# Loading and splitting the first two projection weight blocks (`OWN`) in four K-quarters, interleaved with the modulation blocks

A Trainium2 kernel in raw Bass, reviewed for correctness before it was run.

## The reference

~~~python
import jax, jax.numpy as jnp
from jax import lax
import numpy as np
D_MODEL = 1024
BATCH = 1
SEQ = 256
DEPTH = 1
GRID_W = 64
CTX_LEN = 256
EPS = 1e-6
GROUP_DIM = 64
CONV_GROUPS = 4
CONV_W = CONV_GROUPS * GROUP_DIM
CONV_K = 3
SGU_GROUPS = 4
SGU_W = SGU_GROUPS * GROUP_DIM
CHUNK = 128
NA_HEADS = 8
NA_HEAD_DIM = GROUP_DIM
NA_W = NA_HEADS * NA_HEAD_DIM
NA_KH = 8
NA_KW = 16
MIX_W = CONV_W + SGU_W + NA_W
IN_W = 3 * CONV_W + 2 * SGU_W + 3 * NA_W
PEER_HEADS = 8
PEER_NKEYS = 128
PEER_N = PEER_NKEYS * PEER_NKEYS
PEER_DKEY = 256
PEER_TOPK = 16
TOKEN_BLOCK = 128
kernel_name = "hybrid_conv_sgu_natten_peer_dit"
def rmsnorm(x, g):
    xf = x.astype(jnp.float32)
    y = xf * lax.rsqrt(jnp.mean(xf * xf, axis=-1, keepdims=True) + EPS)
    return (y * g.astype(jnp.float32)).astype(x.dtype)
def group_rmsnorm(y, g, groups):
    shp = y.shape
    y = rmsnorm(y.reshape(*shp[:-1], groups, shp[-1] // groups), g.reshape(groups, -1))
    return y.reshape(shp)
def split_proj(p):
    a = p[..., :3 * CONV_W]
    s = p[..., 3 * CONV_W:3 * CONV_W + 2 * SGU_W]
    qkv = p[..., 3 * CONV_W + 2 * SGU_W:]
    return a, s, qkv
def to_heads(qkv):
    b, t, _ = qkv.shape
    q, k, v = jnp.split(qkv, 3, axis=-1)
    return (q.reshape(b, t, NA_HEADS, NA_HEAD_DIM), k.reshape(b, t, NA_HEADS, NA_HEAD_DIM),
            v.reshape(b, t, NA_HEADS, NA_HEAD_DIM))
def short_conv_mixer(p, w):
    gate_b, gate_c, xin = jnp.split(p, 3, axis=-1)
    z = jnp.pad(gate_c * xin, ((0, 0), (1, 1), (0, 0)))
    conv = z[:, :-2] * w[0] + z[:, 1:-1] * w[1] + z[:, 2:] * w[2]
    return gate_b * conv
def spatial_gating_mixer(p, w_s, b_s, g_v):
    b, t, _ = p.shape
    u, v = jnp.split(jax.nn.gelu(p), 2, axis=-1)
    v = group_rmsnorm(v, g_v, SGU_GROUPS)
    v = v.reshape(b, t // CHUNK, CHUNK, SGU_GROUPS, GROUP_DIM)
    mixed = jnp.einsum('gpq,bnqgc->bnpgc', w_s, v) + b_s.T[None, None, :, :, None]
    return u * mixed.reshape(b, t, SGU_W)
def neighbourhood_attention(q, k, v, kc, vc, rpb):
    b, t, h, dh = q.shape
    rows = t // GRID_W
    kh = min(NA_KH, rows)
    scale = dh ** -0.5
    qg = q.reshape(b, rows, GRID_W, h, dh)
    kg = k.reshape(b, rows, GRID_W, h, dh)
    vg = v.reshape(b, rows, GRID_W, h, dh)
    cols = jnp.arange(GRID_W)
    col_start = jnp.clip(cols - NA_KW // 2, 0, GRID_W - NA_KW)
    col_idx = col_start[:, None] + jnp.arange(NA_KW)[None, :]
    rpb_c = rpb[:, :, col_idx - cols[:, None] + (NA_KW - 1)]
    def row_step(r):
        rs = jnp.clip(r - kh // 2, 0, rows - kh)
        q_r = lax.dynamic_index_in_dim(qg, r, axis=1, keepdims=False)
        k_n = lax.dynamic_slice_in_dim(kg, rs, kh, axis=1)[:, :, col_idx]
        v_n = lax.dynamic_slice_in_dim(vg, rs, kh, axis=1)[:, :, col_idx]
        bias = rpb_c[:, rs + jnp.arange(kh) - r + (NA_KH - 1)]
        s_loc = jnp.einsum('bqhd,biqjhd->bhqij', q_r, k_n) * scale
        s_loc = s_loc + jnp.transpose(bias, (0, 2, 1, 3))[None]
        s_ctx = jnp.einsum('bqhd,bkhd->bhqk', q_r, kc) * scale
        s = jnp.concatenate([s_loc.reshape(b, h, GRID_W, kh * NA_KW), s_ctx], axis=-1)
        pr = jax.nn.softmax(s.astype(jnp.float32), axis=-1).astype(v.dtype)
        p_loc = pr[..., :kh * NA_KW].reshape(b, h, GRID_W, kh, NA_KW)
        p_ctx = pr[..., kh * NA_KW:]
        return (jnp.einsum('bhqij,biqjhd->bqhd', p_loc, v_n)
                + jnp.einsum('bhqk,bkhd->bqhd', p_ctx, vc))
    out = lax.map(row_step, jnp.arange(rows))
    return jnp.transpose(out, (1, 0, 2, 3, 4)).reshape(b, t, h * dh)
def context_attention(qc, kc, vc):
    s = jnp.einsum('bqhd,bkhd->bhqk', qc, kc) * (NA_HEAD_DIM ** -0.5)
    pr = jax.nn.softmax(s.astype(jnp.float32), axis=-1).astype(vc.dtype)
    return jnp.einsum('bhqk,bkhd->bqhd', pr, vc).reshape(qc.shape[0], qc.shape[1], NA_W)
def merge_heads(y_conv, y_sgu, y_na, out_norm_g, w_out):
    y = jnp.concatenate([y_conv, y_sgu, y_na], axis=-1)
    return group_rmsnorm(y, out_norm_g, MIX_W // GROUP_DIM) @ w_out
def peer_ffn(h, w_q, sub_keys, u_tab, v_tab):
    n, d = h.shape
    blocks = h.reshape(n // TOKEN_BLOCK, TOKEN_BLOCK, d)
    def block_step(hb):
        q = (hb @ w_q).reshape(TOKEN_BLOCK, PEER_HEADS, 2, PEER_DKEY // 2)
        s = jnp.einsum('thpd,hpkd->thpk', q, sub_keys).astype(jnp.float32)
        top_s, top_i = lax.top_k(s, PEER_TOPK)
        cand_s = (top_s[:, :, 0, :, None] + top_s[:, :, 1, None, :]).reshape(TOKEN_BLOCK, PEER_HEADS, -1)
        cand_i = (top_i[:, :, 0, :, None] * PEER_NKEYS + top_i[:, :, 1, None, :]).reshape(TOKEN_BLOCK, PEER_HEADS, -1)
        best_s, best_pos = lax.top_k(cand_s, PEER_TOPK)
        expert = jnp.take_along_axis(cand_i, best_pos, axis=-1)
        g = jax.nn.softmax(best_s, axis=-1)
        act = jax.nn.gelu(jnp.einsum('thkd,td->thk', u_tab[expert], hb))
        wgt = g.astype(act.dtype) * act
        return jnp.einsum('thk,thkd->td', wgt, v_tab[expert])
    return lax.map(block_step, blocks).reshape(n, d)
def setup_inputs(seed: int = 0) -> dict:
    key = jax.random.key(seed)
    ks = jax.random.split(key, 21)
    D = D_MODEL
    def nrm(k, shape, s):
        return jax.random.normal(k, shape, jnp.float32) * s
    return {
        "x": nrm(ks[0], (BATCH, SEQ, D), 1.0),
        "c": nrm(ks[1], (BATCH, D), 1.0),
        "ctx": nrm(ks[2], (BATCH, CTX_LEN, D), 1.0),
        "c_ctx": nrm(ks[3], (D,), 1.0),
        "ada_w": nrm(ks[4], (DEPTH, D, 6 * D), 0.5 * D ** -0.5),
        "ada_b": nrm(ks[5], (DEPTH, 6 * D), 0.02),
        "norm1_g": 1.0 + nrm(ks[6], (DEPTH, D), 0.05),
        "w_in": nrm(ks[7], (DEPTH, D, IN_W), D ** -0.5),
        "conv_w": nrm(ks[8], (DEPTH, CONV_K, CONV_W), CONV_K ** -0.5),
        "sgu_w": nrm(ks[9], (DEPTH, SGU_GROUPS, CHUNK, CHUNK), CHUNK ** -0.5),
        "sgu_b": 1.0 + nrm(ks[10], (DEPTH, SGU_GROUPS, CHUNK), 0.1),
        "sgu_norm_g": 1.0 + nrm(ks[11], (DEPTH, SGU_W), 0.05),
        "na_rpb": nrm(ks[12], (DEPTH, NA_HEADS, 2 * NA_KH - 1, 2 * NA_KW - 1), 0.2),
        "out_norm_g": 1.0 + nrm(ks[13], (DEPTH, MIX_W), 0.05),
        "w_out": nrm(ks[14], (DEPTH, MIX_W, D), MIX_W ** -0.5),
        "norm2_g": 1.0 + nrm(ks[15], (DEPTH, D), 0.05),
        "peer_wq": nrm(ks[16], (DEPTH, D, PEER_HEADS * PEER_DKEY), D ** -0.5),
        "peer_subkeys": nrm(ks[17], (DEPTH, PEER_HEADS, 2, PEER_NKEYS, PEER_DKEY // 2), (PEER_DKEY // 2) ** -0.5),
        "peer_u": nrm(ks[18], (DEPTH, PEER_N, D), D ** -0.5),
        "peer_v": nrm(ks[19], (DEPTH, PEER_N, D), 0.5),
        "final_norm_g": 1.0 + nrm(ks[20], (D,), 0.05),
    }
def reference(x, c, ctx, c_ctx, ada_w, ada_b, norm1_g, w_in, conv_w, sgu_w, sgu_b, sgu_norm_g,
              na_rpb, out_norm_g, w_out, norm2_g, peer_wq, peer_subkeys, peer_u, peer_v,
              final_norm_g):
    b, t, d = x.shape
    xc = ctx
    for l in range(DEPTH):
        last = l == DEPTH - 1
        sh1, sc1, g1, sh2, sc2, g2 = jnp.split((jax.nn.silu(c) @ ada_w[l] + ada_b[l])[:, None, :], 6, axis=-1)
        csh1, csc1, cg1, csh2, csc2, cg2 = jnp.split(jax.nn.silu(c_ctx) @ ada_w[l] + ada_b[l], 6, axis=-1)
        h = rmsnorm(x, norm1_g[l]) * (1.0 + sc1) + sh1
        hc = rmsnorm(xc, norm1_g[l]) * (1.0 + csc1) + csh1
        a_l, s_l, qkv_l = split_proj(h @ w_in[l])
        a_c, s_c, qkv_c = split_proj(hc @ w_in[l])
        q, k, v = to_heads(qkv_l)
        qc, kc, vc = to_heads(qkv_c)
        y = merge_heads(short_conv_mixer(a_l, conv_w[l]),
                        spatial_gating_mixer(s_l, sgu_w[l], sgu_b[l], sgu_norm_g[l]),
                        neighbourhood_attention(q, k, v, kc, vc, na_rpb[l]),
                        out_norm_g[l], w_out[l])
        x = x + g1 * y
        h2 = rmsnorm(x, norm2_g[l]) * (1.0 + sc2) + sh2
        if last:
            x = x + g2 * peer_ffn(h2.reshape(-1, d), peer_wq[l], peer_subkeys[l], peer_u[l], peer_v[l]).reshape(x.shape)
        else:
            yc = merge_heads(short_conv_mixer(a_c, conv_w[l]),
                             spatial_gating_mixer(s_c, sgu_w[l], sgu_b[l], sgu_norm_g[l]),
                             context_attention(qc, kc, vc),
                             out_norm_g[l], w_out[l])
            xc = xc + cg1 * yc
            hc2 = rmsnorm(xc, norm2_g[l]) * (1.0 + csc2) + csh2
            f = peer_ffn(jnp.concatenate([h2.reshape(-1, d), hc2.reshape(-1, d)], axis=0),
                         peer_wq[l], peer_subkeys[l], peer_u[l], peer_v[l])
            n_lat = b * t
            x = x + g2 * f[:n_lat].reshape(x.shape)
            xc = xc + cg2 * f[n_lat:].reshape(xc.shape)
    return rmsnorm(x, final_norm_g)
_drawn_inputs = setup_inputs
def setup_inputs(seed=0):
    import zlib
    import numpy as np
    out = dict(_drawn_inputs(seed))
    spreads = {}
    factors = {'sgu_b': 4.66, 'sgu_norm_g': 6.662, 'na_rpb': 4.662, 'out_norm_g': 2.932, 'norm2_g': 2.743}
    for name, (base, spread) in spreads.items():
        noise = np.random.default_rng([zlib.crc32(name.encode()), seed]).standard_normal(out[name].shape)
        drawn = base * np.exp(spread * noise) if base else spread * noise
        out[name] = __import__('jax').numpy.asarray(drawn.astype(out[name].dtype))
    for name, factor in factors.items():
        out[name] = (out[name] * factor).astype(out[name].dtype)
    return out
~~~

## The kernel before

This version passed the check below.

Parts that the change does not touch are left out, as marked.

~~~python
from contextlib import ExitStack
import concourse.bass as bass
from concourse import mybir
F32 = mybir.dt.float32
F32R = mybir.dt.float32r
U32 = mybir.dt.uint32
ALU = mybir.AluOpType
ACT = mybir.ActivationFunctionType
AX = mybir.AxisListType
P = 128
D = 1024
KD = D // P
T = 256
TB = T // P
CTX = 256
KEYS = T + CTX
HEADS, HD = 8, 64
CONV_T = 2
SGU_G = 4
EPS = 1e-6
PH = 8
NK = 128
TOPK = 16
LISTS = 2 * PH
BLK = 256
RING = 4
SIDE = 2
NEG = -1.0e30
LOWEST = -3.0e38
SLOTS = 8
BANKS = 4
CHUNKS = NK
GT = 4
SUB = 32
SUBS = 3
ND = T - SUB * SUBS
ND1 = ND - P
ROWS = PH // 4 * TOPK
DOTS = SUBS * ROWS
GROUPS = ND // GT
MERGE = CHUNKS - GROUPS
A_AT = 8192
SCRATCH = (24576 - A_AT) // ND
EXP_AT = 56
TURN_AT = 72
EARLY = 32
GATHER = 4
WIDE_GATHER = 8
LATE = GROUPS - 1
OUT_BANKS = ((4, 3), (5, 3), (6, 2))
assert A_AT + CHUNKS * ND <= 28672 and EXP_AT < TURN_AT < MERGE
COL_C = 0
COL_ADA_B = COL_C + 2 * KD
COL_N1 = COL_ADA_B + 6 * KD
COL_N2 = COL_N1 + KD
COL_OG = COL_N2 + KD
COL_CONV = COL_OG + KD
COLS = COL_CONV + 3 * CONV_T
SH1, SC1, G1, SH2, SC2, G2 = range(6)
W_IN_BLOCKS = 11
OWN = (("w_in", 4), ("w_in", 3))
ASIDE = ("ada", 4 * G2)
def schedule():
    steps = [("x_squares", 0)]
    behind = []
    splits = []
    def ada(b):
        steps.append(("ada", b))
        behind.append(b)
    def turn():
        if behind:
            b = behind.pop(0)
            steps.append(("spread" if b // 4 == G2 else "column", b))
    for i in range(4):
        ada(4 * SC1 + i)
        if i == 0:
            steps.append(("stat1", 0))
        if i == 1:
            steps.append(("in_part", 0))
        ada(4 * SH1 + i)
        turn()
        turn()
        if i == 0:
            steps += [("split", n) for n in range(len(OWN))]
        steps.append(("scaled_h", i))
        if i >= 2:
            steps.append(("in_part", i - 1))
    steps += [("split", len(OWN)), ("in_part", 3)]
    later = [4 * s + b for s in (G1, SH2, SC2) for b in range(4)]
    for b in (4, 3, 1, 2, 0, 5, 6, 7, 8, 9, 10):
        steps.append(("w_in", b))
        splits.append(("w_in", b))
        if b == 3:
            steps.append(("ctx_squares", 0))
        if b == 4:
            steps.append(("split", len(OWN) + 1))
        elif b != 3 and len(splits) + 1 < W_IN_BLOCKS:
            steps.append(("split", len(splits) + 1))
        turn()
        turn()
        if b == 0:
            steps.append(("gating", 0))
        if b == 9:
            steps += [("squares", 0), ("squares", 1)]
        if b in (7, 8):
            ada(later.pop(0))
        if b not in (3, 4, 10):
            ada(later.pop(0))
        if b == 2:
            steps.append(("stat1", 1))
        if b == 0:
            steps.append(("context", 0))
        if b == 9:
            steps += [("group", 0), ("group", 1)] + [("quarter", q) for q in range(4)]
    splits += [("w_out", b) for b in range(4)]
    pairs = HEADS * TB // 2
# ... lines 117 to 141 left out
    steps += [("squares", 3), ("out_part", 2), ("yn", 2), ("group", 3), ("out_part", 3), ("yn", 3)]
    steps += [("split", q0), ("split", q0 + 1), ("split", q0 + 2), ("w_out", 0), ("stat2", 0), ("x1_turned", 0)]
    steps += [("weight_rest", q0 + 1), ("weight_rest", q0 + 2)]
    ada(4 * G2)
    ada(4 * G2 + 1)
    splits += [("w_q", b) for b in range(PH)]
    for b in range(PH):
        steps.append(("w_q", b))
        turn()
        if b == 0:
            steps.append(("split", q0 + 3))
        if b == 0:
            steps.append(("keys", 0))
        if b == 0:
            steps.append(("split", q0 + 4))
        elif b >= 3 and b < 6:
            steps.append(("split", q0 + b + 2))
        if b >= 2:
            steps.append(("keys", b - 1))
        if b == 3:
            steps += [("rows_turned", n) for n in range(2)]
        if b in (4, 5):
            ada(4 * G2 + b - 2)
    turn()
    steps.append(("keys", PH - 1))
    return steps, splits
def blocks_of(steps):
    out = []
    for kind, b in steps:
        if kind == "w_out":
            out += [("w_out", n) for n in range(4)]
        elif kind in ("ada", "w_in", "w_q"):
            out.append((kind, b))
    out = [b for b in out if b not in OWN]
    for n, b in enumerate(OWN):
        out.insert(2 + n, b)
    waiting = [("ada", 4 * G2 + 1)]
    out = [b for b in out if b not in waiting and b != ASIDE]
    out_first = out.index(("w_out", 0))
    early = out[:out_first]
    side = [("ada", 4 * s + b) for s in (G1, SH2, SC2) for b in range(4)][:10]
    first_side = early.index(side[0]) - RING + 0.5
    asked = {}
    for n, b in enumerate(early):
        mine = [m for m in early[:n] if m not in OWN and (m in side) == (b in side)]
        depth = SIDE if b in side else RING
        if b in OWN or len(mine) < depth:
            asked[b] = first_side if b in side else -1
        else:
            asked[b] = early.index(mine[-depth])
    early = sorted(early, key=lambda b: asked[b])
    out = early + out[out_first:]
    at = out.index(("w_q", RING - 1)) + 1
    out[at:at] = waiting
    out.insert(out.index(("w_q", 0)), ASIDE)
    first = out.index(("w_q", 0))
    second = [b for b in out[first:] if b not in waiting]
    return out, [[b for b in out if b not in second + side and b not in OWN and b != ASIDE], second, side]
LAST_TWO = (4 * SC2 + 2, 4 * SC2 + 3)
def row_slot(n):
    return n % GATHER if n < EARLY else (n - EARLY) % WIDE_GATHER
def row_pace(n):
    before_gates = DOTS - LATE
    if n < EARLY:
        return 10 + 6 * n // 5
    if n < before_gates:
        return row_pace(EARLY - 1) + (3 * (n - EARLY) + 3) // 2
    if n < before_gates + WIDE_GATHER:
        return row_pace(before_gates - 1) + n - before_gates + 1
    return None
def row_fill(n):
    return sum(row_slot(m) == row_slot(n) for m in range(n + 1))
def bank_uses(steps):
# ... lines 215 to 218 left out
    def ring(name, banks=(0, 1, 2, 3)):
        put(name, banks[turn[0] % len(banks)])
        turn[0] += 1
    sections = {SC1: 4, SH1: 5, G1: 6, SH2: 7, SC2: 6}
    for kind, n in steps:
        if kind == "stat1":
            put((kind, n), 7)
        elif kind == "w_in" and n >= 7:
            if n == 10:
                turn[0] = 0
# ... lines 229 to 236 left out
        elif kind == "w_in":
            ring((kind, n, 0))
        elif kind == "column" and n // 4 in (SC1, SH1):
            put(("mod_part", n), sections[n // 4])
        elif kind == "column" and n in LAST_TWO:
            if n == LAST_TWO[0]:
                put(("mod_last", 0), 1)
# ... lines 244 to 246 left out
        elif kind == "score_pair":
            for e in range(2):
                put(("scores", 2 * n + e), (4, 2)[n % 2] + e)
        elif kind == "turned_pair":
            for e in range(2):
# ... lines 252 to 256 left out
            put((kind, n), (2, 3, 0, 3)[n])
        elif kind == "out_part":
            if n in (0, 2):
                for m in (n, n + 1):
                    put(("w_out", m), 4 + m)
        elif kind == "w_out":
            pass
        elif kind == "stat2":
            put((kind, 0), 0)
        elif kind == "x1_turned":
            for j in range(4):
                put((kind, j), (1, 2, 3, 7)[j])
        elif kind in ("squares", "split", "weight_rest", "context", "ctx_squares", "yn", "yn_round", "yn_rest", "quarter", "scores", "scaled_h", "x_squares"):
            pass
        elif kind == "keys":
            put((kind, n), 4 + n % 4)
        elif kind == "ada" and n in (4 * G2, 4 * G2 + 1):
            put((kind, n), 4 + n % 2)
        elif kind == "ada" and n in LAST_TWO:
            put((kind, n), n % 2)
        else:
            if (kind, n) == ("w_q", 0):
                turn[0] = 0
            ring((kind, n))
    return place, used
def build(nc, x_t, ctx_t, cols, rows, sgu_gain, final_gain, constants, sgu_wt, bias_mask, ada_w, w_in,
# ... lines 283 to 285 left out
    place, used = bank_uses(steps)
    ring_of = {block: n for ring in rings for n, block in enumerate(ring)}
    sources = {"ada": ada_w, "w_in": w_in, "w_out": w_out, "w_q": w_q}
    v_rows = peer_v.rearrange("(a b) d -> a b d", b=NK)
    q0 = splits.index(("w_q", 0))
    def whole(n):
        return sum(kind != "w_out" for kind, _ in splits[:n + 1])
    def last_read(block_name):
# ... lines 294 to 297 left out
    with ExitStack() as stack:
        def sbuf(name, shape, dtype=F32):
            return stack.enter_context(nc.sbuf_tensor(name, shape, dtype))
        def sem(name):
            return stack.enter_context(nc.semaphore(name))
        bank = [stack.enter_context(nc.psum_tensor(f"bank{b}", [P, 512], F32)) for b in range(8)]
        with ExitStack() as views:
            def view(name, size, dtype=F32R):
                return views.enter_context(nc.sbuf_tensor(name, [P, size], dtype))
# ... lines 307 to 320 left out
        A = sbuf("A", [P, 32768])
# ... lines 322 to 329 left out
        H = part(KD * KEYS).rearrange("p (k t) -> p k t", k=KD)
        H_lo = h_low[:, :].rearrange("p (k t) -> p k t", k=KD)
        C0 = part(KD * CTX).rearrange("p (k t) -> p k t", k=KD)
        YR = part(KD * T).rearrange("p (k t) -> p k t", k=KD)
        YS = part(KD * T).rearrange("p (k t) -> p k t", k=KD)
        cv_at = at[0]
        CV = part(6 * T).rearrange("p (k t) -> p k t", k=6)
        Z = part(CONV_T * (T + 2)).rearrange("p (k t) -> p k t", k=CONV_T)
        SU = part(2 * T).rearrange("p (k t) -> p k t", k=2)
        SV = part(TB * BLK).rearrange("p (b c) -> p b c", b=TB)
        Q = part(4 * T).rearrange("p (k t) -> p k t", k=4)
        K = part(4 * KEYS).rearrange("p (k t) -> p k t", k=4)
        V = part(4 * 512).rearrange("p (c n) -> p c n", c=4)
        PR = part(3 * KEYS).rearrange("p (b n) -> p b n", b=3)
        PT = part(3 * KEYS).rearrange("p (b c n) -> p b c n", b=3, c=4)
# ... lines 345 to 348 left out
        SVS = PT[:, 0, :, :].rearrange("p c n -> p (c n)").rearrange("p (b c) -> p b c", b=TB)
        sgb_row = PR[0:1, 0:2, :]
        g2_row = A[0:1, 12288:12288 + D]
        WR = part(RING * KD * BLK, 24576).rearrange("p (s k n) -> p s k n", s=RING, k=KD)
# ... lines 353 to 357 left out
        SQ = part(KD * KEYS, 15364).rearrange("p (k t) -> p k t", k=KD)
        YN = A[:, 2048:4096].rearrange("p (k t) -> p k t", k=KD)
        H2 = A[:, 4096:6144].rearrange("p (k t) -> p k t", k=KD)
        SK = A[:, 6144:8192].rearrange("p (l n) -> p l n", l=LISTS)
        QP = A[:, 8192:12288].rearrange("p (l t) -> p l t", l=LISTS)
        S = A[:, 28672:32768].rearrange("p (b l n) -> p b l n", b=TB, l=LISTS)
        BIG = A[:, 24576:26624]
        PICK = A[:, 24576:25600]
# ... lines 366 to 380 left out
        BM = bias[:, :, :].rearrange("p s d -> p (s d)").rearrange("p (h b n) -> p h b n", h=HEADS, b=TB)
# ... lines 382 to 397 left out
        OT = A[:, A_AT:A_AT + KD * ND].rearrange("p (m t) -> p m t", t=ND)
# ... lines 399 to 440 left out
        eps = sbuf("eps", [P, 1])
        gms = sbuf("gms", [P, 3, TB * SGU_G])
        nmax = sbuf("nmax", [P, HEADS * TB])
        psum_ = sbuf("psum_", [P, HEADS * TB])
        pinv = sbuf("pinv", [P, HEADS * TB])
        top_v = sbuf("top_v", [P, TB, 2, TOPK])
        top_i = sbuf("top_i", [P, TB, 2, TOPK], U32)
        gsum = sbuf("gsum", [P, 2, TB * PH])
        fsum = sbuf("fsum", [P, 3, TB * 2])
        consts_in, x_in, ctx_in, cols_in, gating_in, bias_in, subkeys_in, g2_row_in = map(
            sem, ("consts_in", "x_in", "ctx_in", "cols_in", "gating_in", "bias_in", "subkeys_in", "g2_row_in"))
        own_split = sem("own_split")
        aside_full = sem("aside_full")
        own_full = [sem(f"own_full{n}") for n in range(len(OWN))]
        ring_full = [[sem(f"ring{r}_full{s}") for s in range((RING, RING, SIDE)[r])] for r in range(3)]
        bank_full = [sem(f"bank_full{b}") for b in range(8)]
        bank_free = [sem(f"bank_free{b}") for b in range(8)]
        dve_done = sem("dve_done")
        weight_rounded, weight_split, h_full, h_rounded, ctx_ready = map(
            sem, ("weight_rounded", "weight_split", "h_full", "h_rounded", "ctx_ready"))
        query_split = sem("query_split")
        quarter_rounded, quarter_split, first_quarter_split = map(
            sem, ("quarter_rounded", "quarter_split", "first_quarter_split"))
        yn_rounded, yn_split = sem("yn_rounded"), sem("yn_split")
        x_summed, ctx_squared, ctx_summed = map(sem, ("x_summed", "ctx_squared", "ctx_summed"))
# ... lines 466 to 504 left out
        def which(block_name):
            return [block_name in ring for ring in rings].index(True)
        def raw(block_name):
            if block_name in OWN:
                return own[:, OWN.index(block_name)]
            if block_name == ASIDE:
                return aside
            r = which(block_name)
            return (WR, WR2, side_raw)[r][:, ring_of[block_name] % (RING, RING, SIDE)[r]]
        def low(block_name):
            if block_name in OWN:
                return own_lo[:, OWN.index(block_name)]
            return (WR_lo, WR2_lo)[which(block_name)][:, ring_of[block_name] % RING]
        def landed(eng, block_name):
            if block_name in OWN:
                eng.wait_ge(own_full[OWN.index(block_name)], 16)
            elif block_name == ASIDE:
                eng.wait_ge(aside_full, 16)
            else:
                n, r = ring_of[block_name], which(block_name)
                depth = (RING, RING, SIDE)[r]
                eng.wait_ge(ring_full[r][n % depth], 16 * (n // depth + 1))
        @block.sync
        def _(sp):
            sp.dma_start(colv[:, :], cols).then_inc(cols_in, 16)
            sp.dma_start(X1, x_t).then_inc(x_in, 16)
            sp.dma_start(con[:, :], constants).then_inc(consts_in, 16)
            for n, (matrix, b) in enumerate(blocks):
                if (matrix, b) in OWN:
                    sp.dma_start(raw((matrix, b)), sources[matrix][b]).then_inc(own_full[OWN.index((matrix, b))], 16)
                elif (matrix, b) == ASIDE:
                    old = place[("w_in", W_IN_BLOCKS - 1, 1)]
                    sp.wait_ge(bank_full[old[0]], old[1] + 1)
                    sp.dma_start(aside, sources[matrix][b]).then_inc(aside_full, 16)
                else:
                    slot, r = ring_of[(matrix, b)], which((matrix, b))
                    depth = (RING, RING, SIDE)[r]
                    if slot >= depth:
                        old = place[last_read(rings[r][slot - depth])]
                        sp.wait_ge(bank_full[old[0]], old[1] + 1)
                    elif r == 1:
                        old = place[("attend", 3)]
                        sp.wait_ge(bank_full[old[0]], old[1] + 1)
                    sp.dma_start(raw((matrix, b)), sources[matrix][b]).then_inc(ring_full[r][slot % depth], 16)
                if n == 2 * RING + 2:
                    sp.dma_start(C0, ctx_t).then_inc(ctx_in, 16)
                if n == 2 * RING + 4:
                    sp.dma_start(sgb_row, rows[:, 0:2 * KEYS].rearrange("a (e n) -> a e n", e=2)).then_inc(gating_in, 16)
                    sp.dma_start(sg_gain, sgu_gain).then_inc(gating_in, 16)
                    sp.dma_start(swt, sgu_wt).then_inc(gating_in, 16)
                if (matrix, b) == ("w_q", PH - 1):
                    old, use = place[("w_q", 2)]
                    sp.wait_ge(bank_full[old], use + 1)
# ... lines 558 to 600 left out
        def _(pe):
# ... lines 602 to 604 left out
            def split_weights(block_name):
                n = splits.index(block_name)
                if n < q0 + 3:
                    pe.wait_ge(weight_split, whole(n) - len(OWN))
                else:
                    pe.wait_ge(query_split, n - q0 - 2)
# ... lines 611 to 618 left out
            def contract(o, lhs, rhs, ready=None):
# ... lines 620 to 623 left out
                return mm
            def ada(b):
                o = opened(pe, ("ada", b))
                w = weights(("ada", b))
                for k in range(KD):
                    q = slice(32 * (k % 4), 32 * (k % 4) + 32)
                    mm = pe.matmul(o[q, 0:BLK], csil[:, k, :], w[:, k, :], start=(k < 4), stop=(k >= 4),
                                   tile_position=(0, 32 * (k % 4)))
                mm.then_inc(fill_sem(("ada", b)), 1)
            ada_blocks = [b for kind, b in steps if kind == "ada"]
            def column(b):
# ... lines 635 to 686 left out
            def in_part(i):
                (tokens_hi, tokens_lo), (dims_hi, dims_lo) = ((weight_hi[n], low(b)) for n, b in enumerate(OWN))
                pe.wait_ge(own_split, len(OWN) * (i + 1))
                o = [opened(pe, b + (0,)) if i == 0 else bank[place[b + (0,)][0]] for b in OWN]
                for k in (2 * i, 2 * i + 1):
# ... lines 692 to 725 left out
            def score_pair(j):
# ... lines 727 to 734 left out
                for e in range(2):
                    pp = slice(HD * e, HD * e + HD)
                    pe.matmul(o[e][:, :], Q[pp, hp, tb * P:(tb + 1) * P], K[pp, hp, :], start=False, stop=True,
                              skip_group_check=True).then_inc(fill_sem(("scores", 2 * j + e)), 1)
            def turned_pair(j):
                for v in (2 * j, 2 * j + 1):
# ... lines 741 to 841 left out
            for kind, n in steps:
                if kind == "stat1":
# ... lines 844 to 846 left out
                    pe.matmul(o[:, 0:T], ones, SQ[:, 0, n * T:(n + 1) * T], start=True, stop=True)\
                      .then_inc(fill_sem((kind, n)), 1)
                elif kind == "ada":
                    if n == 4 * SC1:
                        pe.wait_ge(silu_ready, 1)
                    ada(n)
                elif kind == "column":
                    column(n)
# ... lines 855 to 858 left out
                elif (kind, n) in OWN:
                    pass
                elif kind == "w_in":
                    in_projection(n)
                elif kind == "gating":
                    gating()
                elif kind == "score_pair":
                    score_pair(n)
                elif kind == "turned_pair":
                    turned_pair(n)
                elif kind == "attend_pair":
                    attend_pair(n)
                elif kind in ("squares", "split", "weight_rest", "context", "ctx_squares", "yn", "yn_round", "yn_rest", "quarter", "scores", "scaled_h",
                              "x_squares"):
                    pass
                elif kind == "group":
                    group_sums(n)
                elif kind == "out_part":
                    out_part(n)
                elif kind == "w_out":
                    out_projection()
                elif kind == "stat2":
                    second_stat()
                elif kind == "x1_turned":
                    turned_x1()
# ... lines 884 to 993 left out
        def _(act):
# ... lines 995 to 998 left out
            act.wait_ge(eps_ready, 1)
            def round_h(part, of=range(KD)):
                for k in of:
                    act.wait_ge(h_full, KD * part + k + 1)
                    act.activation(h_hi[part][:, k, :], H[:, k, part * T:(part + 1) * T], ACT.Copy)\
                       .then_inc(h_rounded, 1)
            def projection(b):
                for half in range(2 if b >= 7 else 1):
# ... lines 1007 to 1013 left out
                    elif b in (5, 6):
                        ins = act.activation(Q[:, 2 * (b - 5):2 * (b - 5) + 2, :], two, ACT.Copy, scale=HD ** -0.5)
                    elif b in (7, 8):
                        ins = act.activation(K[:, 2 * (b - 7) + half, :], o[:, :], ACT.Copy)
                    elif b in (9, 10):
                        ins = act.activation(V[:, 2 * half:2 * half + 2, (b - 9) * BLK:(b - 8) * BLK], two, ACT.Copy)
                    else:
                        ins = act.activation(CV[:, 2 * b:2 * b + 2, :], two, ACT.Copy)
                    ins.then_inc(free_sem(name), 1)
                act.wait_ge(free_sem(name), place[name][1] + 1)
                act.sem_inc(proj_ready, 1)
                if b == 4:
                    act.activation(SVS, SV, ACT.Square).then_inc(sv_ready, 1)
                if b == 3:
                    act.wait_ge(gms_ready, 1)
                    act.activation(gms[:, 1, :], gms[:, 0, :], ACT.Sqrt, bias=eps[:, :], scale=1.0 / HD)\
                       .then_inc(svroot_ready, 1)
            def round_h2(k):
                act.wait_ge(h2_ready, k + 1)
                act.activation(h2_hi[:, k, :], H2[:, k, :], ACT.Copy).then_inc(h2_hi_ready, 1)
            ada_seen = 0
            for kind, n in steps:
                if kind == "split":
                    block_name = splits[n]
                    if hi_free[n]:
                        name = hi_free[n]
                        full(act, last_read(name) if name in splits else name)
                    landed(act, block_name)
                    act.activation(weight_hi[n], raw(block_name), ACT.Copy).then_inc(weight_rounded, 1)
                elif kind == "x_squares":
                    act.wait_ge(x_in, 16)
                    act.activation(SQ[:, :, 0:T], X1, ACT.Square).then_inc(sq_ready, 1)
                elif kind == "scaled_h":
                    round_h(0, (2 * n, 2 * n + 1))
                elif kind == "quarter":
                    name, kk = ("w_out", n // 4), slice(n % 4 * 2, n % 4 * 2 + 2)
                    if n % 4 == 0:
                        free = hi_free[splits.index(name)]
                        if free:
                            full(act, last_read(free))
                        landed(act, name)
                    act.activation(weight_hi[splits.index(name)][:, kk, :], raw(name)[:, kk, :],
                                   ACT.Copy).then_inc(quarter_rounded, 1)
                elif kind == "yn_round" or kind == "yn":
                    for k in (n,) if kind == "yn_round" else (2 * n, 2 * n + 1):
                        act.wait_ge(yn_ready, k + 1)
                        act.activation(yn_hi[:, k, :], YN[:, k, :], ACT.Copy).then_inc(yn_rounded, 1)
                elif kind == "ctx_squares":
                    act.wait_ge(ctx_in, 16)
                    act.activation(SQ[:, :, T:KEYS], C0, ACT.Square).then_inc(ctx_squared, 1)
                elif kind == "context":
                    round_h(1)
                elif kind == "stat1":
# ... lines 1067 to 1069 left out
                elif kind == "ada":
                    o = full(act, (kind, n))
                    act.activation(mrow[:, ada_seen % 2, :], o[:, 0:BLK], ACT.Copy).then_inc(mrow_ready, 1)
                    ada_seen += 1
                    act.wait_ge(mrow_ready, ada_seen)
# ... lines 1075 to 1121 left out
                elif kind == "rows_turned":
                    o = full(act, (kind, n))
                    act.activation(turned_tokens[:, n * 512:(n + 1) * 512], o[:, :], ACT.Copy).then_inc(rows_copied, 1)
                    act.wait_ge(rows_copied, n + 1)
                    act.sem_inc(free_sem((kind, n)), 1)
# ... lines 1127 to 1132 left out
                elif kind == "keys":
                    o = full(act, (kind, n))
                    act.activation(S[:, :, 2 * n:2 * n + 2, :].rearrange("p b l n -> p b (l n)"),
                                   o[:, :].rearrange("p (b n) -> p b n", b=TB), ACT.Copy).then_inc(keys_ready, 1)
                    act.wait_ge(keys_ready, n + 1)
                    act.sem_inc(free_sem((kind, n)), 1)
# ... lines 1139 to 1221 left out
        def _(dve):
# ... lines 1223 to 1238 left out
            def modulation_part(b):
                s, kk = b // 4, slice(2 * (b % 4), 2 * (b % 4) + 2)
                c = 4 * (b % 4)
                o = full(dve, ("mod_part", b))
                bb = colv[:, COL_ADA_B + s * KD:COL_ADA_B + (s + 1) * KD][:, kk].unsqueeze(2).broadcast_to([P, 2, 2])
                link(dve.tensor_tensor(mod[:, s, kk, :], o[:, c:c + 4].rearrange("p (k v) -> p k v", v=2), bb, ALU.add))
                dve.sem_inc(free_sem(("mod_part", b)), 1)
                if s == SC1:
                    link(dve.scalar_tensor_tensor(gain1[:, kk, :], mod[:, SC1, kk, :], 1.0,
                                                  colv[:, COL_N1:COL_N1 + KD][:, kk].unsqueeze(2)
                                                  .broadcast_to([P, 2, 2]), ALU.add, ALU.mult))
            def scale_one(part, k):
                h = H[:, k, part * T:(part + 1) * T]
                dve.tensor_scalar(h, h, gain1[:, k, part:part + 1], mod[:, SH1, k, part:part + 1], ALU.mult,
                                  ALU.add).then_inc(h_full, 1)
            def scale_context():
                for k in range(KD):
                    scale_one(1, k)
                    if k:
                        rest_of_h(1, k - 1)
                rest_of_h(1, KD - 1)
            def scale_two(i):
                kk = slice(2 * i, 2 * i + 2)
                for k in (2 * i, 2 * i + 1):
                    scale_one(0, k)
                dve.wait_ge(weight_rounded, len(OWN))
                for n, b in enumerate(OWN):
                    dve.tensor_tensor(low(b)[:, kk, :], raw(b)[:, kk, :], weight_hi[n][:, kk, :].bitcast(F32),
                                      ALU.subtract).then_inc(own_split, 1)
                for k in (2 * i, 2 * i + 1):
                    rest_of_h(0, k)
            def rest_of_h(part, k):
                tt = slice(part * T, (part + 1) * T)
                dve.wait_ge(h_rounded, KD * part + k + 1)
                dve.tensor_tensor(H_lo[:, k, tt], H[:, k, tt], h_hi[part][:, k, :].bitcast(F32), ALU.subtract)\
                   .then_inc((h_ready, ctx_ready)[part], 1)
            def group_reciprocal(j):
                dve.wait_ge(yroot_ready, j + 1)
# ... lines 1277 to 1283 left out
            def softmax(j):
                for u in (2 * j, 2 * j + 1):
                    o = full(dve, ("scores", u))
                    dve.tensor_reduce(nmax[:, u:u + 1], o[:, :], AX.X, ALU.max, negate=True).then_inc(nmax_ready, 1)
                for v in (2 * j, 2 * j + 1):
                    dve.wait_ge(exp_ready, v + 1)
                    dve.sem_inc(free_sem(("scores", v)), 1)
                    link(dve.reciprocal(pinv[:, v:v + 1], psum_[:, v:v + 1]))
                    dve.tensor_scalar(probs[v % 4], probs[v % 4], pinv[:, v:v + 1], None, ALU.mult)\
                       .then_inc(prob_ready, 1)
            def attended(j):
                o = full(dve, ("attend", j))
                link(dve.tensor_copy(YR[:, 4 + j, :], o[:, 0:T]))
                dve.sem_inc(free_sem(("attend", j)), 1)
                if j % 2:
                    dve.sem_inc(yr_ready, 1)
            def weight_rest(n):
                dve.wait_ge(weight_rounded, whole(n))
                dve.tensor_tensor(low(splits[n]), raw(splits[n]),
                                  weight_hi[n].bitcast(F32), ALU.subtract).then_inc(weight_split, 1)
            pairs = [(e, l) for e in range(2) for l in range(2)]
            steps_done = [0]
            def choose(tb, h, beside):
                def made(ins):
                    ins.then_inc(topk_step, 1)
                    steps_done[0] += 1
                def then(k):
                    beside(k)
                    dve.wait_ge(topk_step, steps_done[0])
                best = [tb * PH + h + e for e in range(2)]
                lists = [S[:, tb, 2 * (h + e) + l, :] for e, l in pairs]
                for n, (e, l) in enumerate(pairs):
                    last = dve.max(top_v[:, e, l, 0:8], lists[n])
                made(last)
                then(1)
                for n, (e, l) in enumerate(pairs):
                    dve.max_index(top_i[:, e, l, 0:8], top_v[:, e, l, 0:8], lists[n])
                    last = dve.match_replace(LS2[:, e, l, :], top_v[:, e, l, 0:8], lists[n], LOWEST)
# ... lines 1322 to 1404 left out
            for kind, n in steps:
# ... lines 1406 to 1494 left out
                elif kind == "stat2":
# ... lines 1496 to 1498 left out
                    LAG = 3
# ... lines 1500 to 1620 left out
            def final_norm(tb):
                dve.wait_ge(froot_ready, tb + 1)
                link(dve.reciprocal(fsum[:, 1, TB + tb:TB + tb + 1], fsum[:, 2, tb:tb + 1]))
                for half in (slice(0, 512), slice(512, D)):
                    dve.scalar_tensor_tensor(x1n[:, tb, half], x1n[:, tb, half], fsum[:, 1, TB + tb:TB + tb + 1],
                                             fin[:, half], ALU.mult, ALU.mult).then_inc(out_ready, 1)
# ... lines 1627 to 1637 left out
        def _(pool):
            pool.wait_ge(ctx_squared, 1)
            for n, rows_left in enumerate((4, 2, 1)):
                if n:
                    pool.wait_ge(ctx_summed, n)
                pool.tensor_tensor(SQ[:, 0:rows_left, T:KEYS], SQ[:, 0:rows_left, T:KEYS],
                                   SQ[:, rows_left:2 * rows_left, T:KEYS], ALU.add).then_inc(ctx_summed, 1)
            for n in range(4, 16):
                quarter_rest(pool, n)
            for b in range(3):
                pool.wait_ge(x1s_ready, b + 1)
                pool.tensor_tensor(YS[:, 2 * b, :], YS[:, 2 * b, :], YS[:, 2 * b + 1, :], ALU.add).then_inc(x1s_added, 1)
            for n in range(q0 + 3, q0 + PH):
                slot = ring_of[splits[n]] % RING
                pool.wait_ge(weight_rounded, whole(n))
                pool.tensor_tensor(WR2_lo[:, slot], WR2[:, slot], weight_hi[n].bitcast(F32), ALU.subtract)\
                    .then_inc(query_split, 1)
            def gather(n):
                s, c, slot = n % DOTS // ROWS, n % ROWS, row_slot(n)
                before = [m for m in range(n) if row_slot(m) == slot]
                if before:
                    pool.wait_ge(row_used, before[-1] + 1)
                if row_pace(n):
                    pool.wait_ge(a_made, row_pace(n))
                pool.indirect_dma_start(gathered[slot], None, peer_u if n < DOTS else peer_v,
                                        bass.IndirectOffsetOnAxis(ap=row_expert[:, s, c:c + 1], axis=0))\
                    .then_inc(row_full[slot], 16)
            pool.wait_ge(a_made, 1)
            pool.memset(A3[:, MERGE:SCRATCH, :], 1.0).then_inc(ones_made, 1)
            for q in range(4):
                pool.wait_ge(expert_ready, q + 1)
                for s in range(SUBS):
                    pool.dma_start(row_expert[q * SUB:(q + 1) * SUB, s, :],
                                   expert[ND1 + s * SUB:ND1 + (s + 1) * SUB, q * ROWS:(q + 1) * ROWS])\
                        .then_inc(expert_in[s], 16)
            pool.wait_ge(rows_laid, 16 * 4 * SUBS)
            for n in range(EARLY):
                if n % ROWS == 0:
                    pool.wait_ge(expert_in[n // ROWS], 16 * 4)
                gather(n)
            pool.wait_ge(scratch_free, 1)
            pool.memset(A3[:, SCRATCH:CHUNKS, :], 1.0).then_inc(ones_made, 1)
            for n in range(EARLY, DOTS):
                if n % ROWS == 0:
                    pool.wait_ge(expert_in[n // ROWS], 16 * 4)
                gather(n)
            pool.wait_ge(choice_ready, TB)
            for s in range(SUBS):
                for q in range(4):
# ... lines 1687 to 1701 left out
def kernel(**inputs):
# ... lines 1703 to 1720 left out
    constants = np.concatenate([np.eye(P), np.ones((P, P)), np.kron(np.eye(2), np.ones((HD, HD))),
                                np.tile(np.arange(P), (P, 1)), np.tile(pick[:, 0:1], (1, P)), pick[:, 0:2],
# ... lines 1723 to 1749 left out
    args = [nc.dram_tensor(k, v.shape, mybir.dt.from_np(v.dtype), kind="ExternalInput").ap()
            for k, v in arrays.items()]
    result = nc.dram_tensor("out_x", (T, D), F32, kind="ExternalOutput").ap()
# ... lines 1753 to 1756 left out
~~~

## The change

The two `OWN` blocks of `w_in` no longer arrive as whole 1 MiB loads ahead of most of the modulation weights. Each is fetched in four K-quarters, and each pair of quarters is queued just behind the `ada` blocks that it will meet. ACT rounds one quarter per `own_quarter` step, DVE subtracts it in `scale_two`, and PE contracts it in `in_part`. The first contraction can then start earlier, and the remaining weight counts drop the two whole splits that no longer exist.

~~~diff
--- before.py
+++ after.py
@@ -79,11 +79,9 @@
             steps.append(("in_part", 0))
         ada(4 * SH1 + i)
         turn()
         turn()
-        if i == 0:
-            steps += [("split", n) for n in range(len(OWN))]
-        steps.append(("scaled_h", i))
+        steps += [("own_quarter", i), ("scaled_h", i)]
         if i >= 2:
             steps.append(("in_part", i - 1))
     steps += [("split", len(OWN)), ("in_part", 3)]
     later = [4 * s + b for s in (G1, SH2, SC2) for b in range(4)]
@@ -172,32 +170,32 @@
             out += [("w_out", n) for n in range(4)]
         elif kind in ("ada", "w_in", "w_q"):
             out.append((kind, b))
     out = [b for b in out if b not in OWN]
-    for n, b in enumerate(OWN):
-        out.insert(2 + n, b)
     waiting = [("ada", 4 * G2 + 1)]
     out = [b for b in out if b not in waiting and b != ASIDE]
     out_first = out.index(("w_out", 0))
     early = out[:out_first]
     side = [("ada", 4 * s + b) for s in (G1, SH2, SC2) for b in range(4)][:10]
     first_side = early.index(side[0]) - RING + 0.5
     asked = {}
     for n, b in enumerate(early):
-        mine = [m for m in early[:n] if m not in OWN and (m in side) == (b in side)]
+        mine = [m for m in early[:n] if (m in side) == (b in side)]
         depth = SIDE if b in side else RING
-        if b in OWN or len(mine) < depth:
+        if len(mine) < depth:
             asked[b] = first_side if b in side else -1
         else:
             asked[b] = early.index(mine[-depth])
     early = sorted(early, key=lambda b: asked[b])
     out = early + out[out_first:]
     at = out.index(("w_q", RING - 1)) + 1
     out[at:at] = waiting
     out.insert(out.index(("w_q", 0)), ASIDE)
+    for i in range(4):
+        out.insert(out.index(("ada", 4 * SH1 + i)) + 1, ("own", i))
     first = out.index(("w_q", 0))
     second = [b for b in out[first:] if b not in waiting]
-    return out, [[b for b in out if b not in second + side and b not in OWN and b != ASIDE], second, side]
+    return out, [[b for b in out if b not in second + side and b[0] != "own" and b != ASIDE], second, side]
 LAST_TWO = (4 * SC2 + 2, 4 * SC2 + 3)
 def row_slot(n):
     return n % GATHER if n < EARLY else (n - EARLY) % WIDE_GATHER
 def row_pace(n):
@@ -265,9 +263,9 @@
             put((kind, 0), 0)
         elif kind == "x1_turned":
             for j in range(4):
                 put((kind, j), (1, 2, 3, 7)[j])
-        elif kind in ("squares", "split", "weight_rest", "context", "ctx_squares", "yn", "yn_round", "yn_rest", "quarter", "scores", "scaled_h", "x_squares"):
+        elif kind in ("squares", "split", "own_quarter", "weight_rest", "context", "ctx_squares", "yn", "yn_round", "yn_rest", "quarter", "scores", "scaled_h", "x_squares"):
             pass
         elif kind == "keys":
             put((kind, n), 4 + n % 4)
         elif kind == "ada" and n in (4 * G2, 4 * G2 + 1):
@@ -449,9 +447,9 @@
         fsum = sbuf("fsum", [P, 3, TB * 2])
         consts_in, x_in, ctx_in, cols_in, gating_in, bias_in, subkeys_in, g2_row_in = map(
             sem, ("consts_in", "x_in", "ctx_in", "cols_in", "gating_in", "bias_in", "subkeys_in", "g2_row_in"))
         own_split = sem("own_split")
-        aside_full = sem("aside_full")
+        aside_full, own_rounded = sem("aside_full"), sem("own_rounded")
         own_full = [sem(f"own_full{n}") for n in range(len(OWN))]
         ring_full = [[sem(f"ring{r}_full{s}") for s in range((RING, RING, SIDE)[r])] for r in range(3)]
         bank_full = [sem(f"bank_full{b}") for b in range(8)]
         bank_free = [sem(f"bank_free{b}") for b in range(8)]
@@ -529,10 +527,12 @@
             sp.dma_start(colv[:, :], cols).then_inc(cols_in, 16)
             sp.dma_start(X1, x_t).then_inc(x_in, 16)
             sp.dma_start(con[:, :], constants).then_inc(consts_in, 16)
             for n, (matrix, b) in enumerate(blocks):
-                if (matrix, b) in OWN:
-                    sp.dma_start(raw((matrix, b)), sources[matrix][b]).then_inc(own_full[OWN.index((matrix, b))], 16)
+                if matrix == "own":
+                    kk = slice(2 * b, 2 * b + 2)
+                    for m, (of, at) in enumerate(OWN):
+                        sp.dma_start(own[:, m, kk, :], sources[of][at][:, kk, :]).then_inc(own_full[m], 16)
                 elif (matrix, b) == ASIDE:
                     old = place[("w_in", W_IN_BLOCKS - 1, 1)]
                     sp.wait_ge(bank_full[old[0]], old[1] + 1)
                     sp.dma_start(aside, sources[matrix][b]).then_inc(aside_full, 16)
@@ -867,9 +867,9 @@
                 elif kind == "turned_pair":
                     turned_pair(n)
                 elif kind == "attend_pair":
                     attend_pair(n)
-                elif kind in ("squares", "split", "weight_rest", "context", "ctx_squares", "yn", "yn_round", "yn_rest", "quarter", "scores", "scaled_h",
+                elif kind in ("squares", "split", "own_quarter", "weight_rest", "context", "ctx_squares", "yn", "yn_round", "yn_rest", "quarter", "scores", "scaled_h",
                               "x_squares"):
                     pass
                 elif kind == "group":
                     group_sums(n)
@@ -1032,9 +1032,14 @@
                 act.wait_ge(h2_ready, k + 1)
                 act.activation(h2_hi[:, k, :], H2[:, k, :], ACT.Copy).then_inc(h2_hi_ready, 1)
             ada_seen = 0
             for kind, n in steps:
-                if kind == "split":
+                if kind == "own_quarter":
+                    kk = slice(2 * n, 2 * n + 2)
+                    for m in range(len(OWN)):
+                        act.wait_ge(own_full[m], 16 * (n + 1))
+                        act.activation(weight_hi[m][:, kk, :], own[:, m, kk, :], ACT.Copy).then_inc(own_rounded, 1)
+                elif kind == "split":
                     block_name = splits[n]
                     if hi_free[n]:
                         name = hi_free[n]
                         full(act, last_read(name) if name in splits else name)
@@ -1260,9 +1265,9 @@
             def scale_two(i):
                 kk = slice(2 * i, 2 * i + 2)
                 for k in (2 * i, 2 * i + 1):
                     scale_one(0, k)
-                dve.wait_ge(weight_rounded, len(OWN))
+                dve.wait_ge(own_rounded, len(OWN) * (i + 1))
                 for n, b in enumerate(OWN):
                     dve.tensor_tensor(low(b)[:, kk, :], raw(b)[:, kk, :], weight_hi[n][:, kk, :].bitcast(F32),
                                       ALU.subtract).then_inc(own_split, 1)
                 for k in (2 * i, 2 * i + 1):
@@ -1297,9 +1302,9 @@
                 dve.sem_inc(free_sem(("attend", j)), 1)
                 if j % 2:
                     dve.sem_inc(yr_ready, 1)
             def weight_rest(n):
-                dve.wait_ge(weight_rounded, whole(n))
+                dve.wait_ge(weight_rounded, whole(n) - len(OWN))
                 dve.tensor_tensor(low(splits[n]), raw(splits[n]),
                                   weight_hi[n].bitcast(F32), ALU.subtract).then_inc(weight_split, 1)
             pairs = [(e, l) for e in range(2) for l in range(2)]
             steps_done = [0]
@@ -1648,9 +1653,9 @@
                 pool.wait_ge(x1s_ready, b + 1)
                 pool.tensor_tensor(YS[:, 2 * b, :], YS[:, 2 * b, :], YS[:, 2 * b + 1, :], ALU.add).then_inc(x1s_added, 1)
             for n in range(q0 + 3, q0 + PH):
                 slot = ring_of[splits[n]] % RING
-                pool.wait_ge(weight_rounded, whole(n))
+                pool.wait_ge(weight_rounded, whole(n) - len(OWN))
                 pool.tensor_tensor(WR2_lo[:, slot], WR2[:, slot], weight_hi[n].bitcast(F32), ALU.subtract)\
                     .then_inc(query_split, 1)
             def gather(n):
                 s, c, slot = n % DOTS // ROWS, n % ROWS, row_slot(n)
~~~

## The check

The check is the build for the chip, then a run in the instruction-level simulator with its race detector on. The run must end, and the outputs must be finite and agree with the reference within bounds. The ways it can end:

A. it passes
B. a data race: two accesses to the same memory (SBUF, PSUM or DRAM) that nothing orders, a PSUM bank conflict among them
C. a semaphore race: a wait that different increments can meet, or an increment or clear that is not ordered with a wait and can change what the wait sees
D. deadlock or hang: instructions wait on each other for ever, whether the build finds the cycle, the simulator stops, or the run times out
E. NaN or inf turns up in an output or on the way
F. wrong values: finite, but they differ from the reference by more than the check allows
G. a read of memory that was never written or still holds another tile's data, or an access out of bounds
H. the build refuses the kernel: no space, an operand or instruction that the hardware rules do not allow, or a check of the builder such as low-precision accumulation
I. the chip stops the program with an error

## The review, before the run

**Landing of the quarters (least trust).** The sync queue now issues, for each quarter, `sp.dma_start(own[:, m, kk, :], ...).then_inc(own_full[m], 16)`. Four DMAs therefore add to one semaphore per block, 64 in all. ACT consumes them with `act.wait_ge(own_full[m], 16 * (n + 1))`, at 16, 32, 48 and 64. The totals match, but the question is which DMA supplies each count.

The queue order is SC1_0, SH1_0, own 0, SC1_1, SH1_1, own 1, SC1_2, SH1_2, own 2, SC1_3, SH1_3, own 3.
- The first four ring blocks carry no slot wait, so own 1 is issued with nothing between it and own 0 that waits for own 0.
- SC1_2 and SH1_2 wait only for PE's reads of SC1_0 and SH1_0. Those come before `in_part 0` and do not depend on any own quarter, so own 2 can also be in flight.
- The first link back is SH1_3. It waits for SH1_1's matmul, which follows `in_part 0`, which needs `own_split >= 2` and so the first ACT wait. That holds back own 3 only.

When ACT waits for 16, up to three DMAs can be adding to the same semaphore. The Trainium skill's DMA: Bandwidth & Descriptors page says that completions are not FIFO within a queue. It also says that a 16·(k+1) wait on a shared semaphore can be met partly by the next DMA's engines, and it asks for one semaphore per in-flight slot. The wait for 32 has the same fault.

The rest of the kernel follows that rule in what is visible. `ring_full[r][s]` and `row_full[slot]` are per slot. `expert_in[s]` is shared by four DMAs but is waited for only at its full `16 * 4`. The old `own_full[n]` had one DMA each.

A detector that treats DMA completions as unordered will report this wait. If it treats one issuing queue as FIFO, the version passes.

**Other counts.**
- `own_rounded`: ACT alone adds 2 per step. DVE waits for `len(OWN) * (i + 1)`, that is 2, 4, 6, 8. Safe.
- `own_split`: still 2 per quarter from DVE, matching PE's `len(OWN) * (i + 1)`. Safe.
- `weight_rounded`: the two OWN splits are gone. The first remaining split is n=2, where `whole(2) - len(OWN)` is 1. The DVE and Pool waits both subtract 2, and PE's `weight_split` wait already did.

**Deadlock.** Own i sits behind SH1_i in the queue and is needed first by ACT's `own_quarter i`. In PE order, own 0 is needed before SH1_1, and it is already issued by then. Own 3 waits, through SH1_3's slot, for `in_part 0`, and on PE is needed first by `in_part 3`. No cycle was found.

**Schedule plumbing.** `own_quarter` is added to the pass lists of `bank_uses` and PE, so it takes no bank. Removing OWN from `early` shifts the indices, but the sort gives the same relative order (w_in1, w_in2, G1_0, G1_1, w_in0). Ring slots are therefore unchanged. `b[0] != "own"` keeps the quarters out of the rings.

**Moved loads.** `n == 2 * RING + 2` now falls on SH1_3, and `+ 4` falls on w_in1, so C0 and the gating rows load slightly earlier. From the visible `part` sizes, C0 and PR lie clear of SQ at 15364–19460.

**Shapes and memory.** `own[:, m, kk, :]` and the source's `[:, kk, :]` are both [128, 2, 256], assuming the source block has the [P, KD, BLK] shape of the old whole load. ACT, DVE and PE use the same `kk`, and each quarter is written before it is read if its DMA has landed. The local name `at` in the sync function shadows only there. `own_quarter` skips the `hi_free` wait, which should be empty for the first two splits.

**Numerics.** The rounding, the subtraction and the contraction order are unchanged.

Chances: A 22%, B 5%, C 66%, D 3%, E 0.5%, F 1%, G 1%, H 1%, I 0.5%.

Forecast: C.

## The result

The version failed with a semaphore race.

~~~text
SemaphoreRace: Activation (I-4228) waits for semaphore $111 own_full0 >= 16, which can be met by SP (I-57) (incremented it to 16) and also by SP (I-67) (incremented it to 48): on hardware the wait may pass after either.
~~~

## The repair

A later version passed the same check. Against the failing version:

~~~diff
--- before.py
+++ after.py
@@ -443,19 +443,19 @@
         pinv = sbuf("pinv", [P, HEADS * TB])
         top_v = sbuf("top_v", [P, TB, 2, TOPK])
         top_i = sbuf("top_i", [P, TB, 2, TOPK], U32)
         gsum = sbuf("gsum", [P, 2, TB * PH])
         fsum = sbuf("fsum", [P, 3, TB * 2])
         consts_in, x_in, ctx_in, cols_in, gating_in, bias_in, subkeys_in, g2_row_in = map(
             sem, ("consts_in", "x_in", "ctx_in", "cols_in", "gating_in", "bias_in", "subkeys_in", "g2_row_in"))
         own_split = sem("own_split")
         aside_full, own_rounded = sem("aside_full"), sem("own_rounded")
-        own_full = [sem(f"own_full{n}") for n in range(len(OWN))]
+        own_full = [sem(f"own_full{i}") for i in range(4)]
         ring_full = [[sem(f"ring{r}_full{s}") for s in range((RING, RING, SIDE)[r])] for r in range(3)]
         bank_full = [sem(f"bank_full{b}") for b in range(8)]
         bank_free = [sem(f"bank_free{b}") for b in range(8)]
         dve_done = sem("dve_done")
         weight_rounded, weight_split, h_full, h_rounded, ctx_ready = map(
             sem, ("weight_rounded", "weight_split", "h_full", "h_rounded", "ctx_ready"))
         query_split = sem("query_split")
         quarter_rounded, quarter_split, first_quarter_split = map(
             sem, ("quarter_rounded", "quarter_split", "first_quarter_split"))
@@ -508,36 +508,34 @@
             if block_name == ASIDE:
                 return aside
             r = which(block_name)
             return (WR, WR2, side_raw)[r][:, ring_of[block_name] % (RING, RING, SIDE)[r]]
         def low(block_name):
             if block_name in OWN:
                 return own_lo[:, OWN.index(block_name)]
             return (WR_lo, WR2_lo)[which(block_name)][:, ring_of[block_name] % RING]
         def landed(eng, block_name):
-            if block_name in OWN:
-                eng.wait_ge(own_full[OWN.index(block_name)], 16)
-            elif block_name == ASIDE:
+            if block_name == ASIDE:
                 eng.wait_ge(aside_full, 16)
             else:
                 n, r = ring_of[block_name], which(block_name)
                 depth = (RING, RING, SIDE)[r]
                 eng.wait_ge(ring_full[r][n % depth], 16 * (n // depth + 1))
         @block.sync
         def _(sp):
             sp.dma_start(colv[:, :], cols).then_inc(cols_in, 16)
             sp.dma_start(X1, x_t).then_inc(x_in, 16)
             sp.dma_start(con[:, :], constants).then_inc(consts_in, 16)
             for n, (matrix, b) in enumerate(blocks):
                 if matrix == "own":
                     kk = slice(2 * b, 2 * b + 2)
                     for m, (of, at) in enumerate(OWN):
-                        sp.dma_start(own[:, m, kk, :], sources[of][at][:, kk, :]).then_inc(own_full[m], 16)
+                        sp.dma_start(own[:, m, kk, :], sources[of][at][:, kk, :]).then_inc(own_full[b], 16)
                 elif (matrix, b) == ASIDE:
                     old = place[("w_in", W_IN_BLOCKS - 1, 1)]
                     sp.wait_ge(bank_full[old[0]], old[1] + 1)
                     sp.dma_start(aside, sources[matrix][b]).then_inc(aside_full, 16)
                 else:
                     slot, r = ring_of[(matrix, b)], which((matrix, b))
                     depth = (RING, RING, SIDE)[r]
                     if slot >= depth:
                         old = place[last_read(rings[r][slot - depth])]
@@ -1029,20 +1027,20 @@
                     act.activation(gms[:, 1, :], gms[:, 0, :], ACT.Sqrt, bias=eps[:, :], scale=1.0 / HD)\
                        .then_inc(svroot_ready, 1)
             def round_h2(k):
                 act.wait_ge(h2_ready, k + 1)
                 act.activation(h2_hi[:, k, :], H2[:, k, :], ACT.Copy).then_inc(h2_hi_ready, 1)
             ada_seen = 0
             for kind, n in steps:
                 if kind == "own_quarter":
                     kk = slice(2 * n, 2 * n + 2)
+                    act.wait_ge(own_full[n], 16 * len(OWN))
                     for m in range(len(OWN)):
-                        act.wait_ge(own_full[m], 16 * (n + 1))
                         act.activation(weight_hi[m][:, kk, :], own[:, m, kk, :], ACT.Copy).then_inc(own_rounded, 1)
                 elif kind == "split":
                     block_name = splits[n]
                     if hi_free[n]:
                         name = hi_free[n]
                         full(act, last_read(name) if name in splits else name)
                     landed(act, block_name)
                     act.activation(weight_hi[n], raw(block_name), ACT.Copy).then_inc(weight_rounded, 1)
                 elif kind == "x_squares":
~~~

## Which parts matter

Each of these was run through the same check:

- the repair without its part at lines 517 to 519 (from `if block_name in OWN:`) of the failing version: passed the check
- only the part of the repair at lines 534 to 534 (from `sp.dma_start(own[:, m, kk, :], sources[of][at][:, kk, :]).then_inc(own`) of the failing version: was refused by the build ("IndexError: list index out of range /   line 1758, in kernel: build(nc, *args, result) /   line 525, in build: @block.sync")
- only the part of the repair at lines 1038 to 1039 (from `for m in range(len(OWN)):`) of the failing version: was refused by the build ("IndexError: list index out of range /   line 1758, in kernel: build(nc, *args, result) /   line 993, in build: @block.scalar")
- the repair without its part at lines 452 to 452 (from `own_full = [sem(f"own_full{n}") for n in range(len(OWN))]`) of the failing version: was refused by the build ("IndexError: list index out of range /   line 1756, in kernel: build(nc, *args, result) /   line 523, in build: @block.sync")
- only the part of the repair at lines 452 to 452 (from `own_full = [sem(f"own_full{n}") for n in range(len(OWN))]`) of the failing version: failed with a semaphore race, as before
- only the part of the repair at lines 517 to 519 (from `if block_name in OWN:`) of the failing version: failed with a semaphore race, as before

## Why

**The fault.** The change splits each `OWN` load into four quarter loads. All four quarters of block `m` still add to one semaphore: `sp.dma_start(own[:, m, kk, :], sources[of][at][:, kk, :]).then_inc(own_full[m], 16)`. ACT reads that semaphore as a running count: `act.wait_ge(own_full[m], 16 * (n + 1))`. A count of 16 does not say which quarter supplied it.

That would be harmless only if a quarter could not be issued before the one before it had landed. Nothing imposes that.
- In the sync queue, own 0 follows `ada` SH1_0 and own 1 follows SH1_1. The four `ada` blocks up to SH1_1 fill the first `RING` = 4 slots and take no slot wait.
- Own 2 follows SC1_2 and SH1_2. These wait for PE to finish with SC1_0 and SH1_0. PE contracts both before `in_part 0`, the first PE step that needs an own quarter.
- Own 3 follows SH1_3, which waits for the slot of SH1_1. PE contracts SH1_1 after `in_part 0`, and `in_part 0` waits for `own_split` at 2. DVE gives that only after `own_rounded` reaches 2, so after ACT's first waits.

So at ACT's first wait, quarters 0, 1 and 2 may all be outstanding on `own_full0`. In issue order they bring it to 16, 32 and 48. The message names the DMA that brings it to 16 and the one that brings it to 48. In issue order the second is the third quarter, and the fourth, at 64, is not named, which is consistent with the queue order.

**The repair.** It turns the indexing round, giving one semaphore per quarter shared by the two blocks.
- `own_full = [sem(f"own_full{i}") for i in range(4)]` makes four semaphores.
- `.then_inc(own_full[b], 16)` has the two DMAs of quarter `b` add to its own semaphore.
- `act.wait_ge(own_full[n], 16 * len(OWN))` waits once for 32, the whole amount that semaphore ever receives.

Only both DMAs complete can give 32, so no other quarter can stand in and the order of the two is irrelevant. This cures the fault rather than hiding it. `expert_in[s]` already followed this pattern: four DMAs, waited for at `16 * 4`.

**Which lines matter.** These three changes go together.
- Line 452 alone still fails with the semaphore race. Four semaphores exist, but `own_full[m]` uses only the first two.
- The `then_inc` alone, or the wait alone, gives an `IndexError` in the build, because the quarter index runs to 3 while the list has two entries.
- The repair without line 452 is refused by an `IndexError` too.

The edit of `landed` at lines 517 to 519 plays no part. Without it the repair passes, and alone it leaves the race. The OWN blocks no longer have a `split` step, so ACT's `split` branch does not call `landed` for them.

**Not settled.** Why the message pairs 16 with 48 rather than with 32 is not shown. Whether the later waits, at 32 and 48, would be reported as well is not shown, since the message reports one wait. A repair with eight semaphores, one per DMA, would follow the same rule, but it was not run.

## On a chip

Yes, it could do harm on a chip: ACT could pass the wait on completions of a later quarter and round bytes of the first quarter that had not landed. This rests on the Trainium skill's page DMA: Bandwidth & Descriptors, which reports stale partitions observed on trn2 when two in-flight DMAs share a semaphore and the wait is for a running multiple of 16. This kernel was not run on a chip.

## The review in hindsight

The review forecast C and named the cause. The deciding step was to ask which DMA supplies each count and to walk the sync queue. It found that the first four ring blocks take no slot wait, that own 2 depends only on PE reads before `in_part 0`, and that SH1_3 is "The first link back". This gave "up to three DMAs can be adding to the same semaphore", and the tool's 16 and 48 agree with it.

It left open whether the detector treats one issuing queue as FIFO, and put 22% on a pass. The run shows that it does not. The remark that "The wait for 32 has the same fault" was not tested, because the message reports only the wait for 16.

The other counts it cleared, `own_rounded`, `own_split` and `weight_rounded - len(OWN)`, are unchanged in the version that passed.

## What to carry to other kernels

When one load is cut into several, look at what its semaphore now counts. If several DMAs can be in flight on it together, a wait for a running count that can be met before all of them have landed does not tell which of them have landed, even when all come from one queue. Where the pieces can be in flight together, give each piece that is waited for separately its own semaphore, or let several DMAs share one and wait only for the full total. To see which DMAs can supply a wait's count, walk each queue that issues onto the semaphore and find the first wait in it that cannot pass before the DMAs counted have landed or before that consumer has passed its own.
